# A change to a kernel

A Trainium2 kernel in raw Bass. Each change is traced through the code before it is run; then its result is given, and at the end why.

## The inputs

From the reference program:

~~~python
D_MODEL = 1024
BATCH = 1
SEQ = 256
DEPTH = 2
MEM_TOKENS = 256
GRID_W = 64
A_HEADS = 4
A_HEAD_DIM = D_MODEL // 8
A_WIDTH = A_HEADS * A_HEAD_DIM
A_CONV = 5
A_CHUNK = 128
B_HEADS = 8
B_HEAD_DIM = D_MODEL // 16
B_WIDTH = B_HEADS * B_HEAD_DIM
NA_ROWS = 8
NA_COLS = 16
C_HEADS = 8
C_HEAD_DIM = D_MODEL // 16
C_WIDTH = C_HEADS * 2 * C_HEAD_DIM
Q_BLOCK = 128
X_HEADS = 4
X_HEAD_DIM = D_MODEL // X_HEADS
FFN_HIDDEN = -(-8 * D_MODEL // (3 * 256)) * 256
ROPE_THETA = 10000.0
LN_EPS = 1e-5
DEEPNORM_ALPHA = (2 * DEPTH) ** 0.25
DEEPNORM_BETA = (8 * DEPTH) ** -0.25
N_EVEN = (DEPTH + 1) // 2
N_ODD = DEPTH // 2
EVEN_IN = 4 * A_WIDTH + 4 * A_HEADS + 3 * B_WIDTH
STATE_NEG = -1e30
MEM_LEN = 256
BLOCK_Q = 128
H_A = 8
DH_A = 64
DC_A = 128
H_IDX = 8
DH_IDX = 64
TOPK_MAX = 256
H_SB = 8
DH_SB = 64
C_CONV = 512
CONV_W = 3
W_A = H_A * DH_A
W_SB = H_SB * DH_SB
W_BRANCH = 512
N_BRANCH = 3
H_X = 4
DH_X = 128
D_FF = 2816
N_BUCKETS = 32
MAX_DISTANCE = 128
N_LN = 4
def setup_inputs(seed=0):
    out = dict(first_inputs(seed))
    for name, value in second_inputs(seed + 1).items():
        if name != "x":
            out[name + "_2"] = value
    return out
def setup_inputs(seed=0):
    import zlib
    import numpy as np
    out = dict(_drawn_inputs(seed))
    spreads = {}
    factors = {'even_rpb': 8.0,
     'odd_lambda': 6.864,
     'odd_subln_g': 7.336,
     'b_gate_2': 8.0,
     'kv_norm_g_2': 8.0,
     'rel_bias_2': 8.0}
    for name, (base, spread) in spreads.items():
        noise = np.random.default_rng([zlib.crc32(name.encode()), seed]).standard_normal(out[name].shape)
        drawn = base * np.exp(spread * noise) if base else spread * noise
        out[name] = __import__('jax').numpy.asarray(drawn.astype(out[name].dtype))
    for name, factor in factors.items():
        out[name] = (out[name] * factor).astype(out[name].dtype)
    return out
~~~

## The kernel

This version passes the check below. Parts that the changes do not touch are left out, as marked.

~~~python
from contextlib import ExitStack
import numpy as np
import concourse.bass as bass
from concourse import mybir
F32 = mybir.dt.float32
F32R = mybir.dt.float32r
ALU = mybir.AluOpType
ACT = mybir.ActivationFunctionType
AX = mybir.AxisListType.X
P = 128
D = 1024
KC = D // P
S = 256
TB = S // P
TILE = 2048
RAW, PARTS = 3, 3
FFN = 2816
HC = FFN // P
ALPHA = 4.0 ** 0.25
EPS = 1e-5
NEG = -1e30
LAM_INIT = 0.8 - 0.6 * float(np.exp(-0.3))
TOPK = 64
FOUND = -3e38
BUCKETS = 32
ROWS = {"even_conv_w": 0, "b_gate_2": 40, "conv_w_2": 88, "kv_norm_g_2": 112, "odd_subln_g": 114}
N_ROWS = 115
CONST = {}
CONST_W = 0
# ... lines 30 to 34 left out
def shape_constants():
# ... lines 36 to 40 left out
    qc, kc = (i % 64)[:, None], (np.arange(S) % 64)[None, :]
# ... lines 42 to 54 left out
    c["cos"] = np.tile(np.cos(ang), (4, 1))
    c["sin"] = np.tile(np.sin(ang), (4, 1))
# ... lines 57 to 70 left out
def program(nc, ctx, A, out, LAST=14):
    def sb(name, shape, dt=F32, on=None):
        return (on or ctx).enter_context(nc.sbuf_tensor(name, shape, dt))
    def sem(name):
        return ctx.enter_context(nc.semaphore(name))
    x = sb("x", [P, TB, D])
    z = sb("z", [P, TB, D])
    xh = sb("xh", [P, KC, S], F32R)
    xl = sb("xl", [P, KC, S], F32R)
# ... lines 80 to 90 left out
    gb = sb("gb", [P, 2, D])
# ... lines 92 to 98 left out
    mv = sb("mv", [P, TB, 4])
# ... lines 100 to 182 left out
    rpb_d = nc.dram_tensor("rpb_rows", [64, 8 * 7 * P], F32, kind="Internal").ap()
    bias_d = nc.dram_tensor("bias_rows", [P, 8 * 512], F32, kind="Internal").ap()
    ps = [ctx.enter_context(nc.psum_tensor(f"bank{b}", [P, 512], F32)) for b in range(8)]
# ... lines 186 to 190 left out
    def sig(name):
        if name not in named:
            named[name] = sem(name)
        return named[name]
    weight_tiles = []
    where = {}
# ... lines 197 to 199 left out
    halves = {}
    def result(name):
        b, n, _, _ = where[name]
        return ps[b], b, n
    SUB = []
# ... lines 205 to 210 left out
    STICK_GATES = {6: 0, 8: 1}
    LATENT_GATES = {-1: 2, 1: 3, 2: 4, 4: 5, 5: 6, 7: 7}
    def open_gate(k):
        return gs[:, k // 2 + 4 * (k % 2), :] if k < 8 else prob[:, k % 2, :]
    def ffn_weights(block_no, layer, which):
        if block_no == 1:
            return A["ffn_w_gu"][layer], A["ffn_w_down"][layer]
        return A["ffn_w_in_2"][layer, which], A["ffn_w_out_2"][layer, which]
    def norm_of(j):
        kind, blk, layer, which = SUB[j]
        if blk == 1:
            return A["ln_g"][layer, j % 3], A["ln_b"][layer, j % 3], 1.0
        n = (j - 6) % 4
        return A["ln_g_2"][layer, n], A["ln_b_2"][layer, n], 0.5 if kind == "ffn" else 1.0
    def cross_of(blk, layer):
        if blk == 1:
            return A["mem"][0], A["mem_wq"][layer], A["mem_wkv"][layer], A["mem_wo"][layer], 2
        return A["mem_2"][0], A["xa_wq_2"][layer], A["xa_wkv_2"][layer], A["xa_wo_2"][layer], 1
    def cross_after(j):
        return j + 1 < LAST and SUB[j + 1][0] == "cross"
    half_names, copies, in_banks, mem_start = [], [], [], {}
    def await_halves(eng, n):
        eng.wait_ge(sig("part_high"), n)
        b, _, _, freed = where[half_names[n - 1]] if in_banks[n - 1] else (None,) * 4
        if in_banks[n - 1]:
            eng.wait_ge(bank_free[b], freed)
        else:
            eng.wait_ge(sig("part_low"), copies[n - 1])
    block = ctx.enter_context(nc.Block())
    @block.tensor
    def _(pe):
        owed = [0]
        def mm(o, a, b, start, stop, full=None, transpose=False):
            ins = pe.transpose(o, a, b) if transpose else pe.matmul(o, a, b, start=start, stop=stop)
            if full is not None:
                bank = where[full][0]
                where[full][2] = len(weight_tiles) - 1
                ins.then_inc(bank_full[bank], 1)
            elif owed[0]:
                ins.then_inc(sig("weights_used"), owed[0])
                owed[0] = 0
        def take(name, ring="work", frees=1):
            b = turn[ring] % 4 + (4 if ring == "work" else 0)
            turn[ring] += 1
            if given[b]:
                pe.wait_ge(bank_free[b], given[b])
            given[b] += frees
            uses[b] += 1
            assert name not in where, name
            where[name] = [b, uses[b], 0, given[b]]
            return ps[b]
        def await_read(*names):
            for name in names:
                pe.wait_ge(bank_free[where[name][0]], where[name][3])
        def weights(pieces, nk):
            n = len(weight_tiles)
            w = sum(piece.shape[-1] for piece in pieces)
            weight_tiles.append((pieces, nk, w))
            pe.wait_ge(sig("w_high"), n + 1)
            pe.wait_ge(sig("w_low"), n + 1)
            s = n % PARTS
            return (wh[:, s, 0:nk * w].rearrange("p (k c) -> p k c", k=nk),
                    wl[:, s, 0:nk * w].rearrange("p (k c) -> p k c", k=nk))
        def three(o, ah, al, bh, bl, first, last, full=None):
            mm(o, ah, bl, first, False)
            mm(o, al, bh, False, False)
            mm(o, ah, bh, False, last, full)
        def parts(name, in_bank=True):
            halves[name] = len(halves)
            half_names.append(name)
            copies.append((copies[-1] if copies else 0) + (not in_bank))
            in_banks.append(in_bank)
        def await_parts(n=None):
            await_halves(pe, len(halves) if n is None else n)
        def proj_T(name, pieces, nk, sh, sl, k0=0, ring="work", frees=1):
            h, l = weights(pieces, nk)
            o = take(name, ring, frees)
            for m in range(2):
                for k in range(nk):
                    c = slice(m * P, m * P + P)
                    three(o[:, m * S:m * S + S], h[:, k, c], l[:, k, c], sh[:, k0 + k, :], sl[:, k0 + k, :],
                          k == 0, k == nk - 1, name if m == 1 and k == nk - 1 else None)
            owed[0] += 1
        def proj_N(names, W, c0, width, k_total, sh, sl, ring="work", frees=1, need=None):
            o = [take(name, ring, frees) for name in names]
            per = min(TILE // width, k_total)
            for k0 in range(0, k_total, per):
                nk = min(per, k_total - k0)
                if need:
                    need(k0 + nk)
                h, l = weights([W[k0 * P:(k0 + nk) * P, c0:c0 + width]], nk)
                for t in range(TB):
                    for k in range(nk):
                        tok = slice(t * P, t * P + P)
                        last = k0 + k == k_total - 1
                        three(o[t][:, 0:width], sh[:, k0 + k, tok], sl[:, k0 + k, tok], h[:, k, :], l[:, k, :],
                              k0 + k == 0, last, names[t] if last else None)
                owed[0] += 1
        def to_T(name, src, ring="work"):
            o = take(name, ring)
            for c in range(4):
                mm(o[:, c * P:c * P + P], src[:, c * P:c * P + P], ident[:, :], True, True,
                   name if c == 3 else None, transpose=True)
        def x_to_T(i):
            for t in range(TB):
                if i == 0:
                    pe.wait_ge(sig("x_loaded"), 16)
                for half in range(2):
                    if i:
                        pe.wait_ge(sig("x_ready"), 4 * (i - 1) + 2 * t + half + 1)
                    to_T(("xT", i, t, half), x[:, t, half * 512:half * 512 + 512])
                    parts(("xT", i, t, half))
        def mem_to_T(j):
            mem_no[0] += 1
            pe.wait_ge(sig("mem_loaded"), 16 * mem_no[0])
            for t in range(TB):
                for half in range(2):
                    to_T(("memT", j, t, half), mem_n[:, t, half * 512:half * 512 + 512])
                    parts(("memT", j, t, half))
        def out_proj(j, W, kc, sh, sl, need=None):
            for half in range(2):
                proj_N([("y", j, t, half) for t in range(TB)], W, half * 512, 512, kc, sh, sl, "acc", need=need)
                if half == 0 and cross_after(j):
                    mem_start[j + 1] = len(halves)
                    mem_to_T(j + 1)
            if cross_after(j):
                cross_kv(j + 1)
        def gate_tile(l_, k):
            n, i = divmod(k, 3)
            c0 = 4296 + 1024 * i + n * S
            proj_T(("bgate", l_, n, i), [A["w_mix_in_2"][l_][:, c0:c0 + S]], KC, xh, xl)
        def conv_tile(l_, i):
            what, c0 = (("cc", 3272), ("ch", 3784), ("cb", 2760))[i % 3]
            n = i // 3
            proj_T((what, l_, n), [A["w_mix_in_2"][l_][:, c0 + n * S:c0 + n * S + S]], KC, xh, xl)
            if what == "cb":
                parts(("yc", l_, n), in_bank=False)
        def cross_kv(j):
            _, blk, layer, _ = SUB[j]
            _, _, wkv, _, c = cross_of(blk, layer)
            await_parts()
            for n in range(2 * c):
                proj_T(("xk", j, n), [wkv[:, n * S:n * S + S]], KC, mh, ml)
            for half in range(c):
                proj_N([("xv", j, t, half) for t in range(TB)], wkv, 512 * c + half * 512, 512, KC, mh, ml)
        def transposed_probs(u, src):
            pe.wait_ge(sig("prob_ready"), unit[0] + u + 1)
            name = ("T", unit[0] + u)
            o = take(name)
            for kb in range(TB):
                for t in range(TB):
                    mm(o[:, kb * S + t * P:kb * S + t * P + P], src(t, kb), ident[:, :], True, True,
                       name if kb == 1 and t == 1 else None, transpose=True)
        def cross(j):
            _, blk, layer, _ = SUB[j]
            _, wq, _, wo, c = cross_of(blk, layer)
            await_parts()
            for n in range(2 * c):
                proj_T(("xq", j, n), [wq[:, n * S:n * S + S]], KC, xh, xl)
            await_read(*[(what, j, n) for what in ("xk", "xq") for n in range(2 * c)])
            await_read(*[("xv", j, t, half) for t in range(TB) for half in range(c)])
            for t in range(4 + 2):
# ... lines 373 to 381 left out
                if t >= 2:
# ... lines 383 to 385 left out
                    for i in range(c):
                        for kb in range(TB):
                            mm(o[:, i * S:i * S + S], xv[:, kb, (c * u + i) * P:(c * u + i + 1) * P],
                               probT[:, u % 2, kb * S:kb * S + S], kb == 0, kb == 1,
                               ("O", unit[0] + u) if i == c - 1 and kb == 1 else None)
                    parts(("O", unit[0] + u))
            unit[0] += 4
            await_parts()
            out_proj(j, wo, 4 * c, oh, ol)
        def ffn(j):
            _, blk, layer, which = SUB[j]
            wgu, wdown = ffn_weights(blk, layer, which)
            await_parts()
            base = len(halves)
            for q in range(HC // 2):
                proj_T(("gate", j, q), [wgu[:, q * S:q * S + S]], KC, xh, xl)
                proj_T(("up", j, q), [wgu[:, FFN + q * S:FFN + q * S + S]], KC, xh, xl)
                parts(("hid", j, q), in_bank=False)
            out_proj(j, wdown, HC, hh, hl, need=lambda k: await_parts(base + (k + 1) // 2))
        def even(j):
            W = A["even_w_in"][0]
            await_parts()
            h, l = weights([W[:, 2048:2064]], KC)
            o = take("gates")
            for t in range(TB):
# ... lines 411 to 490 left out
            def score(u):
                r = slice(64 * (u % 2), 64 * (u % 2) + 64)
                o = take(("S", unit[0] + u))
                for tb in range(TB):
                    mm(o[:, tb * S:tb * S + S], bq[r, u // 2, tb * P:tb * P + P], bk[r, u // 2, :], True, True,
                       ("S", unit[0] + u) if tb == 1 else None)
# ... lines 497 to 511 left out
            unit[0] += 8
            await_parts()
            out_proj(j, A["even_w_out"][0], KC, oh, ol)
        def heads_out(name, u, v_of, p_of):
            o = take(name, "acc") if u % 2 == 0 else ps[where[name][0]]
            r = slice(64 * (u % 2), 64 * (u % 2) + 64)
            for kb in range(TB):
                mm(o[r, 0:S], v_of(kb), p_of(kb), kb == 0, kb == 1, name if u % 2 and kb == 1 else None)
            if u % 2:
                parts(name)
        def odd(j):
            W = A["odd_w_in"][0]
            await_parts()
            pe.wait_ge(sig("odd_loaded"), 16)
            for n in range(8 + 1):
                if n < 8:
                    proj_T(("rp", n), [W[:, n * S:n * S + S]], KC, xh, xl)
                if n >= 1:
                    await_read(("rp", n - 1))
                    o = take(("rot", n - 1), "acc")
                    mm(o[:, :], oc[:, 0:P], rs[:, (n - 1) % 2, :], True, True, ("rot", n - 1))
            for half in range(2):
                proj_N([("dv", t, half) for t in range(TB)], W, 2048 + half * 512, 512, KC, xh, xl)
            await_read(*[("dv", t, half) for t in range(TB) for half in range(2)])
            pe.wait_ge(sig("rope_done"), 8)
            for t in range(8 + 2):
                if t < 8:
                    for c in range(2):
                        r = slice(64 * c, 64 * c + 64)
                        o = take(("S", unit[0] + t, c))
                        for tb in range(TB):
                            mm(o[:, tb * S:tb * S + S], rq[r, t, tb * P:tb * P + P], rq[r, 8 + t, :], True, True,
                               ("S", unit[0] + t, c) if tb == 1 else None)
                if 1 <= t <= 8:
                    u = t - 1
                    buf = (prob, logit)[u % 2]
                    transposed_probs(u, lambda tb, kb: buf[:, 0, tb * S + kb * P:tb * S + kb * P + P])
                if t >= 2:
                    u = t - 2
                    await_read(("T", unit[0] + u))
                    o = take(("O", unit[0] + u), "acc")
                    for tb in range(TB):
                        for kb in range(TB):
                            mm(o[:, tb * P:tb * P + P], probT[:, u % 2, kb * S + tb * P:kb * S + tb * P + P],
                               dv[:, kb, u * P:u * P + P], kb == 0, kb == 1,
                               ("O", unit[0] + u) if tb == 1 and kb == 1 else None)
            for u in range(8):
                pe.wait_ge(sig("diff_normed"), u + 1)
                o = take(("OT", u))
                for tb in range(TB):
                    mm(o[:, tb * P:tb * P + P], on[:, u, tb, :], ident[:, :], True, True,
                       ("OT", u) if tb == 1 else None, transpose=True)
                parts(("OT", u), in_bank=False)
            unit[0] += 8
            await_parts()
            out_proj(j, A["odd_w_out"][0], KC, oh, ol)
        def merge(j):
            _, _, l_, _ = SUB[j]
            W = A["w_mix_in_2"][l_]
            await_parts()
            proj_N([("ckv", l_, t) for t in range(TB)], W, 512, P, KC, xh, xl)
            h, l = weights([W[:, 1152:1216], W[:, 1152:1216], W[:, 1216:1224]], KC)
# ... lines 574 to 667 left out
            unit[0] += 8
            await_parts()
            for n in range(4):
                for i in range(3):
# ... lines 672 to 674 left out
                parts(("merged", l_, n), in_bank=False)
            await_parts()
            out_proj(j, A["w_mix_out_2"][l_], KC, oh, ol)
        unit = [0]
        mem_no = [0]
        tri_le, tri_ge = ec[:, 0:P], ec[:, P:2 * P]
        pe.wait_ge(sig("ident_loaded"), 16)
        x_to_T(0)
        pe.wait_ge(sig("rows_loaded"), 16 * 5)
        o = take("cols")
        mm(o[:, 0:N_ROWS], prow[0:N_ROWS, :], ident[0:N_ROWS, 0:N_ROWS], True, True, "cols", transpose=True)
        program_of = {"even": even, "odd": odd, "merge": merge, "cross": cross, "ffn": ffn}
        for j, (kind, _, _, _) in enumerate(SUB[:LAST]):
            program_of[kind](j)
            if j + 1 < LAST:
                x_to_T(j + 1)
    raw_done = []
    for n, (pieces, _, _) in enumerate(weight_tiles):
        raw_done.append(16 * len(pieces) + (raw_done[n - RAW] if n >= RAW else 0))
    def raw_tile(n):
        _, nk, w = weight_tiles[n]
        return raw[:, n % RAW, 0:nk * w]
    @block.scalar
    def _(act):
        tile = [0]
        step = [0]
        high_no = [0]
        unit = [0]
        def split_to(n):
            while tile[0] <= min(n, len(weight_tiles) - 1):
                t = tile[0]
                act.wait_ge(raw_full[t % RAW], raw_done[t])
                if t >= PARTS:
                    act.wait_ge(sig("weights_used"), t - PARTS + 1)
                _, nk, w = weight_tiles[t]
                act.activation(wh[:, t % PARTS, 0:nk * w], raw_tile(t), ACT.Copy).then_inc(sig("w_high"), 1)
                tile[0] += 1
        def ahead(name):
            split_to(where[name][2] + PARTS - 1)
        def get(name):
            b, n, _, _ = where[name]
            ahead(name)
            act.wait_ge(bank_full[b], n)
            return ps[b]
        def await_read(name):
            act.wait_ge(bank_free[where[name][0]], where[name][3])
        def free(name, ins):
            ins.then_inc(bank_free[where[name][0]], 1)
        def link(ins):
            step[0] += 1
            ins.then_inc(sig("act_step"), 1)
            act.wait_ge(sig("act_step"), step[0])
        def high(name, dst, src):
            assert halves[name] == high_no[0], name
            high_no[0] += 1
            act.activation(dst, src, ACT.Copy).then_inc(sig("part_high"), 1)
        def wait(name, n):
            act.wait_ge(sig(name), n)
        def quad(ap):
            return ap.rearrange("p (c s) -> p c s", c=4)
        def two(ap):
            return ap.rearrange("p (c s) -> p c s", c=2)
        def x_to_T(i):
            for t in range(TB):
                for half in range(2):
                    o = get(("xT", i, t, half))
                    high(("xT", i, t, half), xh[:, half * 4:half * 4 + 4, t * P:t * P + P], quad(o[:, :]))
        def norm(j):
            ahead(("y", j, 1, 1))
            for t in range(TB):
                wait("var_ready", 2 * j + t + 1)
                act.activation(mv[:, t, 2:3], mv[:, t, 1:2], ACT.Sqrt).then_inc(sig("std_ready"), 1)
        def out_proj(j):
            if cross_after(j):
                for t in range(TB):
                    for half in range(2):
                        name = ("memT", j + 1, t, half)
                        high(name, mh[:, half * 4:half * 4 + 4, t * P:t * P + P], quad(get(name)[:, :]))
            norm(j)
            if cross_after(j):
                c = cross_of(SUB[j + 1][1], 0)[4]
                for n in range(2 * c):
                    name = ("xk", j + 1, n)
                    o = get(name)
                    free(name, act.activation(xk[:, 2 * n:2 * n + 2, :], two(o[:, :]), ACT.Copy))
        def exps(g, src, dst, k0=0):
            for tb in range(TB):
                ins = act.activation(dst[:, tb * S:tb * S + S], src[:, tb * S:tb * S + S], ACT.Exp,
                                     bias=nmax[:, g % 2, k0 + tb:k0 + tb + 1],
                                     accum_out=psum_e[:, g % 2, k0 + tb:k0 + tb + 1])
            return ins
        def probs_T(g):
            name = ("T", g)
            o = get(name)
            free(name, act.activation(probT[:, g % 2, :], o[:, :], ACT.Copy))
        def softmax(n_units, biased, after=None):
# ... lines 771 to 788 left out
            unit[0] += n_units
        def cross(j):
            c = cross_of(SUB[j][1], 0)[4]
            for n in range(2 * c):
# ... lines 793 to 798 left out
            def after(u):
                name = ("O", base + u)
                o = get(name)
                high(name, oh[:, c * u:c * u + c, :], o[:, 0:c * S].rearrange("p (c s) -> p c s", c=c))
            softmax(4, False, after)
            out_proj(j)
        def ffn(j):
            for q in range(HC // 2 + 1):
                if q < HC // 2:
                    o = get(("gate", j, q))
                    free(("gate", j, q), act.activation(gate_s[:, q % 2, :], o[:, :], ACT.Silu))
                if q >= 1:
                    ahead(("up", j, q - 1))
                    await_read(("up", j, q - 1))
                    high(("hid", j, q - 1), hh[:, 2 * q - 2:2 * q, :], two(hid[:, (q - 1) % 2, :]))
            out_proj(j)
# ... lines 815 to 867 left out
            def after(u):
                if u % 2:
                    name = ("O", base + u - 1)
                    o = get(name)
                    high(name, oh[:, 4 + u // 2, :], o[:, 0:S])
            softmax(8, True, after)
            out_proj(j)
        def odd(j):
            wait("lam_sums", 1)
            act.activation(lam[:, 2:4], lam[:, 0:2], ACT.Exp).then_inc(sig("lam_exp"), 1)
            for n in range(8):
                o = get(("rp", n))
                if n >= 2:
                    wait("rope_done", n - 1)
                free(("rp", n), act.activation(rs[:, n % 2, :], o[:, :], ACT.Copy,
                                                            scale=0.125 if n < 4 else 1.0))
            for t in range(8 + 1):
                if t < 8:
                    g = unit[0] + t
                    for c in range(2):
                        src = get(("S", g, c))
                        wait("neg_max", g + 1)
                        free(("S", g, c), exps(g, src, (prob, logit)[t % 2][:, c, :], k0=2 * c))
                if t >= 1:
                    probs_T(unit[0] + t - 1)
            wait("diff_var", 1)
            act.activation(oss[:, 1, :], oss[:, 0, :], ACT.Sqrt).then_inc(sig("diff_std"), 1)
            for u in range(8):
                await_read(("OT", u))
                high(("OT", u), oh[:, u, :], osq[:, u % 2, :])
            unit[0] += 8
            out_proj(j)
        def gate_tile(l_, k):
            n, i = divmod(k, 3)
            name = ("bgate", l_, n, i)
            o = get(name)
            if k >= 10:
                await_read(("branch", l_, (k - 2) // 3, (k - 2) % 3))
            for m in range(2):
                r = ROWS["b_gate_2"] + (l_ * 3 + i) * 8 + 2 * n + m
                ins = act.activation(open_gate(k)[:, m * S:m * S + S], o[:, m * S:m * S + S], ACT.Sigmoid,
                                     bias=pc[:, r:r + 1])
            free(name, ins)
        def conv_tile(l_, i):
            n = i // 3
            if i % 3 == 0:
                o = get(("cc", l_, n))
                if n:
                    wait("part_low", copies[halves[("yc", l_, 0)]])
                free(("cc", l_, n), act.activation(bm[:, 1, :], o[:, :], ACT.Copy))
            elif i % 3 == 2:
                get(("cb", l_, n))
                await_read(("cb", l_, n))
                high(("yc", l_, n), yh[:, 8 + 2 * n:10 + 2 * n, :], two(bm[:, 1, :]))
        def merge(j):
# ... lines 923 to 988 left out
            for n in range(4):
                for i in range(3):
                    if 3 * n + i >= 8:
                        gate_tile(l_, 3 * n + i)
                ahead(("branch", l_, n, 2))
                wait("merged_ready", 4 * l_ + n + 1)
                high(("merged", l_, n), oh[:, 2 * n:2 * n + 2, :], two(logit[:, n % 2, :]))
            out_proj(j)
        split_to(1)
        x_to_T(0)
        program_of = {"even": even, "odd": odd, "merge": merge, "cross": cross, "ffn": ffn}
        for j, (kind, _, _, _) in enumerate(SUB[:LAST]):
            program_of[kind](j)
            if j + 1 < LAST:
                x_to_T(j + 1)
    @block.vector
    def _(dve):
        tile = [0]
        step = [0]
        low_no = [0]
        unit = [0]
        biased_no = [0]
        def split_to(n):
            while tile[0] <= min(n, len(weight_tiles) - 1):
                t = tile[0]
                dve.wait_ge(raw_full[t % RAW], raw_done[t])
                dve.wait_ge(sig("w_high"), t + 1)
                if t >= PARTS:
                    dve.wait_ge(sig("weights_used"), t - PARTS + 1)
                _, nk, w = weight_tiles[t]
                dve.tensor_tensor(wl[:, t % PARTS, 0:nk * w], raw_tile(t),
                                  wh[:, t % PARTS, 0:nk * w].bitcast(F32), ALU.subtract)\
                   .then_inc(sig("w_low"), 1)
                tile[0] += 1
        def ahead(name):
            split_to(where[name][2] + PARTS - 1)
        def get(name):
            b, n, _, _ = where[name]
            ahead(name)
            dve.wait_ge(bank_full[b], n)
            return ps[b]
        def free(name, ins):
            ins.then_inc(bank_free[where[name][0]], 1)
        def await_read(name):
            dve.wait_ge(bank_free[where[name][0]], where[name][3])
        def wait(name, n):
            dve.wait_ge(sig(name), n)
        def link(ins):
            step[0] += 1
            ins.then_inc(sig("dve_step"), 1)
            dve.wait_ge(sig("dve_step"), step[0])
        def low(name, dst, src, hi, from_bank=True):
            assert halves[name] == low_no[0], name
            low_no[0] += 1
            wait("part_high", low_no[0])
            assert in_banks[low_no[0] - 1] == from_bank, name
            ins = dve.tensor_tensor(dst, src, hi.bitcast(F32), ALU.subtract)
            if from_bank:
                free(name, ins)
            else:
                ins.then_inc(sig("part_low"), 1)
        def copy_used(name):
            wait("part_low", copies[halves[name]])
        def quad(ap):
            return ap.rearrange("p (c s) -> p c s", c=4)
        def two(ap):
            return ap.rearrange("p (c s) -> p c s", c=2)
        def along(v, n):
            return v.unsqueeze(2).broadcast_to([P, v.shape[1], n])
        def x_to_T(i):
            for t in range(TB):
                for half in range(2):
                    name = ("xT", i, t, half)
                    o = get(name)
                    c = slice(half * 4, half * 4 + 4)
                    low(name, xl[:, c, t * P:t * P + P], quad(o[:, :]), xh[:, c, t * P:t * P + P])
        def out_proj(j):
            _, _, c = norm_of(j)
            def residual(t, half):
                f = slice(half * 512, half * 512 + 512)
                name = ("y", j, t, half)
                o = get(name)
                free(name, dve.scalar_tensor_tensor(z[:, t, f], x[:, t, f], ALPHA / c, o[:, :], ALU.mult, ALU.add))
                await_read(name)
                link(dve.bn_stats(stat[:, t, half, :], z[:, t, f]))
            for t in range(TB):
                residual(t, 0)
            if cross_after(j):
                for t in range(TB):
                    for h2 in range(2):
                        name = ("memT", j + 1, t, h2)
                        o = get(name)
                        k = slice(h2 * 4, h2 * 4 + 4)
                        low(name, ml[:, k, t * P:t * P + P], quad(o[:, :]), mh[:, k, t * P:t * P + P])
            ahead(("y", j, 1, 1))
            for t in range(TB):
                residual(t, 1)
                link(dve.bn_aggr(mv[:, t, 0:2], stat[:, t, 0:2, :]))
                dve.tensor_scalar(mv[:, t, 1:2], mv[:, t, 1:2], EPS / c ** 2, None, ALU.add)\
                   .then_inc(sig("var_ready"), 1)
                if t == 0:
                    wait("gains_loaded", 32 * (j + 1))
                link(dve.scalar_tensor_tensor(z[:, t, :], z[:, t, :], mv[:, t, 0:1], gb[:, 0, :],
                                              ALU.subtract, ALU.mult))
                wait("std_ready", 2 * j + t + 1)
                link(dve.reciprocal(mv[:, t, 3:4], mv[:, t, 2:3]))
                for half in range(2):
                    f = slice(half * 512, half * 512 + 512)
                    dve.scalar_tensor_tensor(x[:, t, f], z[:, t, f], mv[:, t, 3:4], gb[:, 1, f],
                                             ALU.mult, ALU.add).then_inc(sig("x_ready"), 1)
            if cross_after(j):
                c = cross_of(SUB[j + 1][1], 0)[4]
                for half in range(c):
                    for t in range(TB):
                        name = ("xv", j + 1, t, half)
                        o = get(name)
                        free(name, dve.tensor_copy(xv[:, t, half * 512:half * 512 + 512], o[:, :]))
        def softmax(n_units, biased, after=None):
            for t in range(n_units + 2):
                if t < n_units:
                    neg_max(unit[0] + t, biased)
                if 1 <= t <= n_units:
                    normalise(unit[0] + t - 1, biased)
                if t >= 2 and after:
                    after(t - 2)
            unit[0] += n_units
        def neg_max(g, biased):
            o = get(("S", g))
            if biased:
                dve.wait_ge(sig("bias_ready"), biased_no[0] + 1)
                if g >= 2:
                    wait("neg_max", g - 1)
                free(("S", g), dve.tensor_tensor(logit[:, g % 2, :], o[:, :], bm[:, g % 2, :], ALU.add))
                await_read(("S", g))
                o = logit[:, g % 2, :]
                biased_no[0] += 1
            dve.tensor_reduce(nmax[:, g % 2, 0:2], two(o[:, :] if not biased else o), AX, ALU.max, negate=True)\
               .then_inc(sig("neg_max"), 1)
        def normalise(g, biased):
            if biased:
                wait("exp_done", biased_done[0] + 1)
                biased_done[0] += 1
            else:
                await_read(("S", g))
            link(dve.reciprocal(rden[:, g % 2, 0:2], psum_e[:, g % 2, 0:2]))
            dve.tensor_tensor(two(prob[:, g % 2, :]), two(prob[:, g % 2, :]), along(rden[:, g % 2, 0:2], S),
                              ALU.mult).then_inc(sig("prob_ready"), 1)
        def cross(j):
            c = cross_of(SUB[j][1], 0)[4]
            base = unit[0]
            def after(u):
                name = ("O", base + u)
                o = get(name)
                k = slice(c * u, c * u + c)
                low(name, ol[:, k, :], o[:, 0:c * S].rearrange("p (c s) -> p c s", c=c), oh[:, k, :])
            split_to(where[("S", base)][2] + PARTS - 1)
            softmax(4, False, after)
            out_proj(j)
        def ffn(j):
            for q in range(HC // 2 + 1):
                if q < HC // 2:
                    name = ("up", j, q)
                    o = get(name)
                    await_read(("gate", j, q))
                    if q >= 2:
                        copy_used(("hid", j, q - 2))
                    free(name, dve.tensor_tensor(hid[:, q % 2, :], gate_s[:, q % 2, :], o[:, :], ALU.mult))
                if q >= 1:
                    k = slice(2 * q - 2, 2 * q)
                    low(("hid", j, q - 1), hl[:, k, :], two(hid[:, (q - 1) % 2, :]), hh[:, k, :], False)
            out_proj(j)
# ... lines 1160 to 1282 left out
            def after(u):
                if u % 2:
                    name = ("O", base + u - 1)
                    o = get(name)
                    low(name, ol[:, 4 + u // 2, :], o[:, 0:S], oh[:, 4 + u // 2, :])
# ... lines 1288 to 1433 left out
            def choose(tb):
                w = P * (tb + 1)
                for r in range(TOPK // 8):
                    link(dve.max(top8[:, :], score[:, tb, 0:w]))
                    link(dve.match_replace(score[:, tb, 0:w], top8[:, :], score[:, tb, 0:w], FOUND))
                link(dve.tensor_scalar(selm[:, tb, :], score[:, tb, :], FOUND / 3, NEG, ALU.is_ge, ALU.mult))
                dve.tensor_tensor(selm[:, tb, :], selm[:, tb, :], sc_[:, tb * S:tb * S + S], ALU.add)\
                   .then_inc(sig("chosen"), 1)
# ... lines 1442 to 1514 left out
        split_to(0)
        x_to_T(0)
        o = get("cols")
        free("cols", dve.tensor_copy(pc[:, 0:N_ROWS], o[:, 0:N_ROWS]))
        await_read("cols")
        program_of = {"even": even, "odd": odd, "merge": merge, "cross": cross, "ffn": ffn}
        for j, (kind, _, _, _) in enumerate(SUB[:LAST]):
            program_of[kind](j)
            if j + 1 < LAST:
                x_to_T(j + 1)
    @block.gpsimd
    def _(pool):
        step = [0]
        unit = [0]
        biased = [0]
        mems = [0]
        def await_read(name):
            pool.wait_ge(bank_free[where[name][0]], where[name][3])
        def link(ins):
            step[0] += 1
            ins.then_inc(sig("pool_step"), 1)
            pool.wait_ge(sig("pool_step"), step[0])
        def const(dst, name, width, what):
            c0 = CONST[name][0]
            pool.dma_start(dst, A["consts"][:, c0:c0 + width]).then_inc(sig(what), 16)
        def gains(j):
            if j:
                pool.wait_ge(sig("x_ready"), 4 * j)
            g, b, _ = norm_of(j)
            for i, v in enumerate((g, b)):
                pool.dma_start(gb[:, i, :], v.partition_broadcast(P)).then_inc(sig("gains_loaded"), 16)
        def mem_load(j):
            if not cross_after(j) or j >= LAST:
                return
            await_halves(pool, mem_start[j + 1])
            pool.dma_start(mem_n[:, :, :], cross_of(SUB[j + 1][1], 0)[0].rearrange("(t p) d -> p t d", p=P))\
                .then_inc(sig("mem_loaded"), 16)
        def cross(j):
            unit[0] += 4
        def ffn(j):
            pass
        def even(j):
            def load(u):
                for r in range(4):
                    src = bass.AP(tensor=rpb_d.tensor, offset=(u * 7 + 3 - r) * P + 63,
                                  ap=[[7 * 8 * P - 1, 64], [P, 4], [1, 64]])
                    q = slice(64 * (r % 2), 64 * (r % 2) + 64)
                    c0 = (r // 2) * S
                    pool.dma_start(bm[q, u % 2, c0:c0 + S].rearrange("p (a c) -> p a c", a=4), src)\
                        .then_inc(sig(f"bias_loaded{u % 2}"), 16)
            def mask(u):
                pool.wait_ge(sig(f"bias_loaded{u % 2}"), 64 * (u // 2 + 1))
                m = ec[:, 256:512].unsqueeze(1).broadcast_to([P, 2, S])
                b = bm[:, u % 2, :].rearrange("p (t s) -> p t s", t=2)
                pool.tensor_tensor(b, b, m, ALU.add).then_inc(sig("bias_ready"), 1)
# ... lines 1570 to 1595 left out
        def odd(j):
            const(oc[:, :], "rot", 640, "odd_loaded")
            pool.dma_start(lamt[:, :, :].rearrange("p a e -> p (a e)"),
                           A["odd_lambda"][0].rearrange("a e -> (a e)").partition_broadcast(P))\
                .then_inc(sig("lam_loaded"), 16)
            unit[0] += 8
        def merge(j):
# ... lines 1603 to 1610 left out
            def load(u):
                src = bass.AP(tensor=bias_d.tensor, offset=u * 512 + 127, ap=[[8 * 512 - 1, P], [1, 384]])
                pool.dma_start(gth[:, u % 2, :], src).then_inc(sig(f"distance_loaded{u % 2}"), 16)
# ... lines 1614 to 1620 left out
            pool.wait_ge(sig("chosen"), 2 * (l_ + 1))
            pool.wait_ge(sig("part_low"), copies[halves[("yc", l_, 1)]])
            for u in range(8):
                if u >= 2:
# ... lines 1625 to 1652 left out
    def _(sp):
        c0 = CONST["ident"][0]
        sp.dma_start(ident[:, :], A["consts"][:, c0:c0 + P]).then_inc(sig("ident_loaded"), 16)
        sp.dma_start(x[:, :, :], A["x"][0].rearrange("(t p) d -> p t d", p=P)).then_inc(sig("x_loaded"), 16)
        for t, (pieces, nk, w) in enumerate(weight_tiles):
            if t >= RAW:
                sp.wait_ge(sig("w_high"), t - RAW + 1)
                sp.wait_ge(sig("w_low"), t - RAW + 1)
            dst = raw_tile(t).rearrange("p (k c) -> p k c", k=nk)
            c0 = 0
            for piece in pieces:
                c1 = c0 + piece.shape[-1]
                sp.dma_start(dst[:, :, c0:c1], piece.rearrange("(k p) c -> p k c", p=P))\
                  .then_inc(raw_full[t % RAW], 16)
                c0 = c1
        sp.wait_ge(sig("x_ready"), 4 * LAST)
        sp.dma_start(out[0].rearrange("(t p) d -> p t d", p=P), x[:, :, :]).then_inc(out_stored, 16)
        sp.wait_ge(out_stored, 16)
def kernel(**inputs):
# ... lines 1672 to 1675 left out
    for name, value in [*inputs.items(), ("consts", shape_constants())]:
        a = np.ascontiguousarray(value)
        arrays[f"in_{name}"] = a
        args[name] = nc.dram_tensor(f"in_{name}", a.shape, mybir.dt.from_np(a.dtype), kind="ExternalInput").ap()
    out = nc.dram_tensor("out_0", (1, S, D), F32, kind="ExternalOutput").ap()
# ... lines 1681 to 1685 left out
~~~

## The check

Each version is built for the chip and then run in the instruction-level simulator with its race detector on. The run must end, and the outputs must be finite and agree with the reference within bounds. A version can fail by a data race, a semaphore race, a deadlock, NaN or inf, wrong values, a read of memory that it has not written, or a refusal by the build. The simulator fills memory that was never written with NaN and refuses most reads of bytes that still belong to an earlier tile.

## Change 1, to the kernel above

~~~diff
--- before.py
+++ after.py
@@ -282,11 +282,13 @@
             in_banks.append(in_bank)
         def await_parts(n=None):
             await_halves(pe, len(halves) if n is None else n)
-        def proj_T(name, pieces, nk, sh, sl, k0=0, ring="work", frees=1):
+        def proj_T(name, pieces, nk, sh, sl, k0=0, ring="work", frees=1, entry=False):
             h, l = weights(pieces, nk)
             o = take(name, ring, frees)
             for m in range(2):
                 for k in range(nk):
+                    if entry and m == 0 and k % 4 == 0:
+                        await_parts(len(halves) - 1 + k // 4)
                     c = slice(m * P, m * P + P)
                     three(o[:, m * S:m * S + S], h[:, k, c], l[:, k, c], sh[:, k0 + k, :], sl[:, k0 + k, :],
                           k == 0, k == nk - 1, name if m == 1 and k == nk - 1 else None)
@@ -311,8 +313,8 @@
             for c in range(4):
                 mm(o[:, c * P:c * P + P], src[:, c * P:c * P + P], ident[:, :], True, True,
                    name if c == 3 else None, transpose=True)
-        def x_to_T(i):
-            for t in range(TB):
+        def x_to_T(i, blocks=range(TB)):
+            for t in blocks:
                 if i == 0:
                     pe.wait_ge(sig("x_loaded"), 16)
                 for half in range(2):
@@ -327,14 +329,50 @@
                 for half in range(2):
                     to_T(("memT", j, t, half), mem_n[:, t, half * 512:half * 512 + 512])
                     parts(("memT", j, t, half))
-        def out_proj(j, W, kc, sh, sl, need=None):
-            for half in range(2):
-                proj_N([("y", j, t, half) for t in range(TB)], W, half * 512, 512, kc, sh, sl, "acc", need=need)
-                if half == 0 and cross_after(j):
+        def y_tile(j, W, half, k0, kc):
+            if k0 == 0:
+                for t in range(TB):
+                    take(("y", j, t, half), "acc")
+            return weights([W[k0 * P:min(k0 + 4, kc) * P, half * 512:half * 512 + 512]], min(4, kc - k0))
+        def y_products(j, t, half, k0, kc, sh, sl, tile):
+            h, l = tile
+            name = ("y", j, t, half)
+            o = ps[where[name][0]]
+            for k in range(k0, min(k0 + 4, kc)):
+                tok = slice(t * P, t * P + P)
+                three(o[:, :], sh[:, k, tok], sl[:, k, tok], h[:, k - k0, :], l[:, k - k0, :], k == 0, k == kc - 1,
+                      name if k == kc - 1 else None)
+        def y_step(j, W, half, k0, kc, sh, sl):
+            tile = y_tile(j, W, half, k0, kc)
+            for t in range(TB):
+                y_products(j, t, half, k0, kc, sh, sl, tile)
+            owed[0] += 1
+        def out_proj(j, W, kc, sh, sl, need=None, steps=None):
+            if steps is None:
+                steps = [(half, k0) for half in range(2) for k0 in range(0, kc, 4)]
+            held = 0 if cross_after(j) else 3 if kc > KC else 2
+            for half, k0 in steps[:len(steps) - held]:
+                if need:
+                    need(min(k0 + 4, kc))
+                y_step(j, W, half, k0, kc, sh, sl)
+                if half == 0 and k0 + 4 >= kc and cross_after(j):
                     mem_start[j + 1] = len(halves)
                     mem_to_T(j + 1)
+            tiles = []
+            for half, k0 in steps[len(steps) - held:]:
+                if need:
+                    need(min(k0 + 4, kc))
+                tiles.append(y_tile(j, W, half, k0, kc))
+                y_products(j, 0, half, k0, kc, sh, sl, tiles[-1])
+            for i, (half, k0) in enumerate(steps[len(steps) - held:]):
+                if i == held - 1 and j + 1 < LAST:
+                    x_to_T(j + 1, [0])
+                y_products(j, 1, half, k0, kc, sh, sl, tiles[i])
+                owed[0] += 1
             if cross_after(j):
                 cross_kv(j + 1)
+            elif j + 1 < LAST:
+                x_to_T(j + 1, [1])
         def gate_tile(l_, k):
             n, i = divmod(k, 3)
             c0 = 4296 + 1024 * i + n * S
@@ -352,6 +390,8 @@
             for n in range(2 * c):
                 proj_T(("xk", j, n), [wkv[:, n * S:n * S + S]], KC, mh, ml)
             for half in range(c):
+                if half == c - 1:
+                    x_to_T(j)
                 proj_N([("xv", j, t, half) for t in range(TB)], wkv, 512 * c + half * 512, 512, KC, mh, ml)
         def transposed_probs(u, src):
             pe.wait_ge(sig("prob_ready"), unit[0] + u + 1)
@@ -395,10 +435,9 @@
         def ffn(j):
             _, blk, layer, which = SUB[j]
             wgu, wdown = ffn_weights(blk, layer, which)
-            await_parts()
             base = len(halves)
             for q in range(HC // 2):
-                proj_T(("gate", j, q), [wgu[:, q * S:q * S + S]], KC, xh, xl)
+                proj_T(("gate", j, q), [wgu[:, q * S:q * S + S]], KC, xh, xl, entry=q == 0)
                 proj_T(("up", j, q), [wgu[:, FFN + q * S:FFN + q * S + S]], KC, xh, xl)
                 parts(("hid", j, q), in_bank=False)
             out_proj(j, wdown, HC, hh, hl, need=lambda k: await_parts(base + (k + 1) // 2))
@@ -521,11 +560,10 @@
                 parts(name)
         def odd(j):
             W = A["odd_w_in"][0]
-            await_parts()
             pe.wait_ge(sig("odd_loaded"), 16)
             for n in range(8 + 1):
                 if n < 8:
-                    proj_T(("rp", n), [W[:, n * S:n * S + S]], KC, xh, xl)
+                    proj_T(("rp", n), [W[:, n * S:n * S + S]], KC, xh, xl, entry=n == 0)
                 if n >= 1:
                     await_read(("rp", n - 1))
                     o = take(("rot", n - 1), "acc")
@@ -686,8 +724,6 @@
         program_of = {"even": even, "odd": odd, "merge": merge, "cross": cross, "ffn": ffn}
         for j, (kind, _, _, _) in enumerate(SUB[:LAST]):
             program_of[kind](j)
-            if j + 1 < LAST:
-                x_to_T(j + 1)
     raw_done = []
     for n, (pieces, _, _) in enumerate(weight_tiles):
         raw_done.append(16 * len(pieces) + (raw_done[n - RAW] if n >= RAW else 0))
@@ -734,8 +770,8 @@
             return ap.rearrange("p (c s) -> p c s", c=4)
         def two(ap):
             return ap.rearrange("p (c s) -> p c s", c=2)
-        def x_to_T(i):
-            for t in range(TB):
+        def x_to_T(i, blocks=range(TB)):
+            for t in blocks:
                 for half in range(2):
                     o = get(("xT", i, t, half))
                     high(("xT", i, t, half), xh[:, half * 4:half * 4 + 4, t * P:t * P + P], quad(o[:, :]))
@@ -744,6 +780,8 @@
             for t in range(TB):
                 wait("var_ready", 2 * j + t + 1)
                 act.activation(mv[:, t, 2:3], mv[:, t, 1:2], ACT.Sqrt).then_inc(sig("std_ready"), 1)
+                if j + 1 < LAST and not cross_after(j):
+                    x_to_T(j + 1, [t])
         def out_proj(j):
             if cross_after(j):
                 for t in range(TB):
@@ -757,6 +795,7 @@
                     name = ("xk", j + 1, n)
                     o = get(name)
                     free(name, act.activation(xk[:, 2 * n:2 * n + 2, :], two(o[:, :]), ACT.Copy))
+                x_to_T(j + 1)
         def exps(g, src, dst, k0=0):
             for tb in range(TB):
                 ins = act.activation(dst[:, tb * S:tb * S + S], src[:, tb * S:tb * S + S], ACT.Exp,
@@ -999,8 +1038,6 @@
         program_of = {"even": even, "odd": odd, "merge": merge, "cross": cross, "ffn": ffn}
         for j, (kind, _, _, _) in enumerate(SUB[:LAST]):
             program_of[kind](j)
-            if j + 1 < LAST:
-                x_to_T(j + 1)
     @block.vector
     def _(dve):
         tile = [0]
@@ -1055,8 +1092,8 @@
             return ap.rearrange("p (c s) -> p c s", c=2)
         def along(v, n):
             return v.unsqueeze(2).broadcast_to([P, v.shape[1], n])
-        def x_to_T(i):
-            for t in range(TB):
+        def x_to_T(i, blocks=range(TB)):
+            for t in blocks:
                 for half in range(2):
                     name = ("xT", i, t, half)
                     o = get(name)
@@ -1071,8 +1108,10 @@
                 free(name, dve.scalar_tensor_tensor(z[:, t, f], x[:, t, f], ALPHA / c, o[:, :], ALU.mult, ALU.add))
                 await_read(name)
                 link(dve.bn_stats(stat[:, t, half, :], z[:, t, f]))
-            for t in range(TB):
-                residual(t, 0)
+            by_block = SUB[j][0] == "cross"
+            if not by_block:
+                for t in range(TB):
+                    residual(t, 0)
             if cross_after(j):
                 for t in range(TB):
                     for h2 in range(2):
@@ -1082,23 +1121,30 @@
                         low(name, ml[:, k, t * P:t * P + P], quad(o[:, :]), mh[:, k, t * P:t * P + P])
             ahead(("y", j, 1, 1))
             for t in range(TB):
+                if by_block:
+                    residual(t, 0)
                 residual(t, 1)
                 link(dve.bn_aggr(mv[:, t, 0:2], stat[:, t, 0:2, :]))
                 dve.tensor_scalar(mv[:, t, 1:2], mv[:, t, 1:2], EPS / c ** 2, None, ALU.add)\
                    .then_inc(sig("var_ready"), 1)
                 if t == 0:
                     wait("gains_loaded", 32 * (j + 1))
-                link(dve.scalar_tensor_tensor(z[:, t, :], z[:, t, :], mv[:, t, 0:1], gb[:, 0, :],
-                                              ALU.subtract, ALU.mult))
-                wait("std_ready", 2 * j + t + 1)
-                link(dve.reciprocal(mv[:, t, 3:4], mv[:, t, 2:3]))
                 for half in range(2):
                     f = slice(half * 512, half * 512 + 512)
+                    link(dve.scalar_tensor_tensor(z[:, t, f], z[:, t, f], mv[:, t, 0:1], gb[:, 0, f],
+                                                  ALU.subtract, ALU.mult))
+                    if half == 0:
+                        wait("std_ready", 2 * j + t + 1)
+                        link(dve.reciprocal(mv[:, t, 3:4], mv[:, t, 2:3]))
                     dve.scalar_tensor_tensor(x[:, t, f], z[:, t, f], mv[:, t, 3:4], gb[:, 1, f],
                                              ALU.mult, ALU.add).then_inc(sig("x_ready"), 1)
+                if j + 1 < LAST and not cross_after(j):
+                    x_to_T(j + 1, [t])
             if cross_after(j):
                 c = cross_of(SUB[j + 1][1], 0)[4]
                 for half in range(c):
+                    if half == c - 1:
+                        x_to_T(j + 1)
                     for t in range(TB):
                         name = ("xv", j + 1, t, half)
                         o = get(name)
@@ -1520,8 +1566,6 @@
         program_of = {"even": even, "odd": odd, "merge": merge, "cross": cross, "ffn": ffn}
         for j, (kind, _, _, _) in enumerate(SUB[:LAST]):
             program_of[kind](j)
-            if j + 1 < LAST:
-                x_to_T(j + 1)
     @block.gpsimd
     def _(pool):
         step = [0]
~~~

### Trace

1. The diff, in order.
- `proj_T` gains `entry`: partial `await_parts` before k = 0 and k = 4 of m = 0.
- PE `x_to_T` gains `blocks`.
- PE `out_proj` is rebuilt from `y_tile`, `y_products` and `y_step`: banks of the "acc" ring, `weights_used` through `owed`, and the last `held` weight tiles (0, 2 or 3) are run for t = 0 first, then for t = 1, with `x_to_T(j + 1, [0])` before the last t = 1 piece and `[1]` after.
- `cross_kv` calls `x_to_T(j)` before the last `xv` half.
- `ffn` and `odd` drop the full `await_parts()` and use `entry`.
- The three main loops lose `x_to_T(j + 1)`.
- ACT: `norm` transposes block t after its Sqrt; after `xk` in the cross case.
- DVE: `by_block` order of residuals, z normalised by halves, `x_to_T` after each block or before the last `xv` half.

2. `entry`: is the partial wait enough? At ffn entry let L = `len(halves)`; the last four entries are t0h0, t0h1, t1h0, t1h1. k = 0 waits for L-1, which covers t0h0, t0h1 and t1h0, so chunks 0–3 of both token blocks are split. k = 4 waits for L, which covers chunks 4–7. `await_halves` uses `part_high` and the bank's freed count of the half named. The low parts are issued by one DVE in the same order, and t1h0's and t1h1's banks carry their own counts. m = 1 follows in PE program order. This closes on `await_parts(len(halves) - 1 + k // 4)`.

3. `cross_kv` with `x_to_T(j)`: do the half numbers agree? The PE appends the four memT halves and then the four xT halves. ACT does memT, `norm`, xk, `x_to_T(j + 1)`. DVE does memT, the norm, xv half 0 when c = 2, xT, and then the last xv half. The `high` and `low` asserts match. PE waits at xT for `x_ready`, which DVE's norm supplies without needing any later PE work, since held = 0 there and all y tiles have been issued in full. ACT's `ahead(("y", j, 1, 1))` to n+2 needs tile n-1 used. With held = 0, that release rides on the first product of tile n. No stall here.

4. z by halves on DVE: each half's z write goes through `link`, the reciprocal is linked, and the x write then reads z, mv[3] and gb. The half 1 stt reads only its own z half. `x_ready` still rises four times per j. This closes on the `link` lines.

5. Held tiles: can PE obtain the last one? Take kc = 8 and no cross after j (a cross sublayer). Steps are (0,0), (0,4), (1,0), (1,4), held = 2; call the last tile n, so the held tiles are n-1 and n. `y_step` on n-2 ends with `owed[0] += 1`. The first product of tile n-1 for t = 0 carries that release, making `weights_used` equal n-1 (tiles 0..n-2). Splitting tile n needs `weights_used` >= n-3+1 = n-2. That is met, so t = 0 products of both held tiles run, and ("y", j, 0, 1) is signalled full. For held = 3 the tiles are n-2, n-1, n. Tile n needs n-2, which the first product on tile n-2 supplies. This too is met.

6. What happens next on PE with held = 2? Loop i = 0 issues `y_products(j, 1, ...)` on tile n-1; `owed` was zero, so nothing is released there, and then `owed[0] += 1` records n-1. Loop i = 1 is `held - 1`, so `x_to_T(j + 1, [0])` comes first. Its line is `pe.wait_ge(sig("x_ready"), 4 * (i - 1) + 2 * t + half + 1)`, that is 4j+1. The release of tile n-1 is attached only to the next `mm` without `full`, which is the first transpose behind that wait. So while PE waits, `weights_used` stays at n-1.

7. Does anything that leads to `x_ready` 4j+1 need `weights_used` = n? DVE `out_proj` runs `ahead(("y", j, 1, 1))` before its block loop. That is `split_to(where[name][2] + PARTS - 1)`, and `where[full][2]` is `len(weight_tiles) - 1` when the full product is traced. `x_to_T` adds no weight tile, so the value is n and the target is n+2. Even without that line, `get(("y", j, 0, 1))` has the same tile index, n. For tile t = n+2 the loop does `dve.wait_ge(sig("weights_used"), t - PARTS + 1)`, which is n+2-3+1 = n. It also waits for `w_high` n+3.

8. Is tile n+2 perhaps absent or already split? `min(n, len(weight_tiles) - 1)` does not cut it: the next sublayer (ffn after a cross) adds dozens of tiles. DVE cannot have split it before, because that split needs the same `weights_used` value n, which has not yet existed. ACT is no better: `norm` starts with `ahead(("y", j, 1, 1))`, whose tile n+2 waits for `weights_used` >= n before any `std_ready` is given. The block-0 Sqrt is behind it.

9. The ring is complete. PE waits for `x_ready` 4j+1; DVE gives it only after the `ahead` that needs `weights_used` n and, further, after `std_ready`; ACT gives `std_ready` only after its own `ahead`, needing the same n; PE's release of tile n-1 sits behind the `x_ready` wait. No other engine increments `weights_used` in the printed lines.

10. Does held = 3 (ffn, kc = 22) escape? Loop i = 1's first product on n-1 releases n-2, giving n-1. Tile n-1 is owed when i = 2 enters `x_to_T`. The same value n is missing. The last sublayer has no `x_to_T`, but earlier ones do.

11. Is it met at all? SUB is left out, but `cross_of` and `norm_of` show cross and ffn sublayers, and a cross cannot be followed by another cross everywhere up to 14; ffn(j) is no cross either. The first sublayer not followed by a cross and not the last one stalls. Parts of even, odd, merge and softmax are left out; the ring uses none of them.

12. Other places, briefly: `gains` still waits for `x_ready` 4j; `gb` is loaded for j after the previous norm ends. xh is rewritten for j+1 only after `x_ready`, past sub j's projections. Neither gives an earlier failure.

13. Weighing: the cycle of steps 6–9 depends on program order and counts alone, so it happens on every schedule. No race or wrong value was found before it. The forecast is a hang at the first out-projection whose next sublayer is not a cross.

Verdict before the run: it deadlocks (chance of passing: 4 in 100).

### Result

The version deadlocked.

~~~text
DeadlockException: Deadlock detected!
simulate(): machine quiescent with 13 timeline(s) still parked — deadlock:
  Core 0: ACT waits for PE, PE waits for DVE, DVE waits for ACT.
  Core 0: ACT is stuck at I-17955 (Activation, kernel.py:746): weights_used (Sem126) is 33 and must be >= 34. PE I-1864 (Matmult, kernel.py:244) would add 1, but comes 1 instruction after I-1863, where PE is stuck; 344 more instructions would add to it.
  Core 0: PE is stuck at I-1863 (EventSemaphore, just before kernel.py:244): x_ready (Sem138) is 4 and must be >= 5. DVE I-20747 (TensorScalarPtr, kernel.py:1139) would add 1, but comes 12 instructions after I-20726, where DVE is stuck; 51 m
~~~

## Trying a fix

Steps 6 to 9 found this ring. Here j = 1: PE waits for `x_ready` 5, holding tile 33's release; ACT needs `weights_used` 34 to split tile 36; DVE needs ACT. The release must ride on a product issued before the wait. The message is cut at its end.

~~~diff
--- before.py
+++ after.py
@@ -335,5 +335,5 @@
                     take(("y", j, t, half), "acc")
             return weights([W[k0 * P:min(k0 + 4, kc) * P, half * 512:half * 512 + 512]], min(4, kc - k0))
-        def y_products(j, t, half, k0, kc, sh, sl, tile):
+        def y_products(j, t, half, k0, kc, sh, sl, tile, between=None):
             h, l = tile
             name = ("y", j, t, half)
@@ -343,4 +343,6 @@
                 three(o[:, :], sh[:, k, tok], sl[:, k, tok], h[:, k - k0, :], l[:, k - k0, :], k == 0, k == kc - 1,
                       name if k == kc - 1 else None)
+                if between and k == k0:
+                    between()
         def y_step(j, W, half, k0, kc, sh, sl):
             tile = y_tile(j, W, half, k0, kc)
@@ -366,7 +368,6 @@
                 y_products(j, 0, half, k0, kc, sh, sl, tiles[-1])
             for i, (half, k0) in enumerate(steps[len(steps) - held:]):
-                if i == held - 1 and j + 1 < LAST:
-                    x_to_T(j + 1, [0])
-                y_products(j, 1, half, k0, kc, sh, sl, tiles[i])
+                between = (lambda: x_to_T(j + 1, [0])) if i == held - 1 and j + 1 < LAST else None
+                y_products(j, 1, half, k0, kc, sh, sl, tiles[i], between)
                 owed[0] += 1
             if cross_after(j):
~~~

The first t = 1 product of the last tile now carries the release of the tile before it, so both splitters pass and `x_ready` can rise. The transposes then run inside an open accumulation, but in banks of the work ring, while y stays in the acc ring. Every last tile has at least two k chunks, so the full signal still comes afterwards. The remaining risk is a later fault in left-out parts that this early stall hid. Chance of passing: 84 in 100.

The patched version passed the check.

The run confirms that the ring is gone and that no second fault was hidden, in the simulator's check; the patched version was not run on a chip. The patch cures the fault and keeps the split into blocks. It gives up the first k chunk of the last held tile as work left for after the block 0 transposes. The sentence "The release must ride on a product issued before the wait" is too strong: by the printed counts, a target one tile lower in `ahead` on both ACT and DVE, which `get` also calls, would break this ring too, since splitting tile n+1 needs only `weights_used` n-1. That was not run.

## Why change 1 failed

Before the change, `x_to_T` ran after `out_proj`, so the first product of the last tile carried the release of the tile before it, ahead of any `x_ready` wait.

The rule comes from the code: waits and increments in program order. A chip would hang too; the Trainium skill's page on debugging hangs lists an unsatisfiable set of semaphore waits as a usual cause.

The trace in hindsight. Steps 6 to 9 hold and decided it. Step 10's count for three held tiles also recomputes to n-1 against n, though the failing run stalls before it could show that. Step 11 rested on the left-out `SUB`; the result settles that j = 0 finished and j = 1 stalled. The patched version keeps the `entry`, `cross_kv` and half-width norm lines of steps 2 to 4, so those changes ran clean there.

To carry over. When a reorder puts a wait between the last use of a buffer and the later instruction that carries its release, recount every wait that needs that release, prefetches included, and test whether the awaited value depends on one of them.
